# A change to a kernel

A Trainium2 kernel in Tile. Each change is traced through the code before it is run; then its result is given, and at the end why.

## The inputs

From the reference program:

~~~python
D_MODEL = 1024
BATCH = 1
SEQ = 512
DEPTH = 2
CTX_LEN = 256
GRID_W = 64
Q_BLOCK = 128
ROPE_THETA = 10000.0
EPS = 1e-6
F_GROUPS = 4
F_GROUP_DIM = 128
F_WIDTH = F_GROUPS * F_GROUP_DIM
MLA_HEADS = 8
MLA_Q_RANK = 256
MLA_KV_RANK = 256
MLA_NOPE_DIM = 64
MLA_ROPE_DIM = 32
MLA_QK_DIM = MLA_NOPE_DIM + MLA_ROPE_DIM
MLA_V_DIM = 64
MLA_WIDTH = MLA_HEADS * MLA_V_DIM
GQA_HEADS = 8
GQA_KV_HEADS = 2
GQA_GROUP = GQA_HEADS // GQA_KV_HEADS
GQA_HEAD_DIM = 64
GQA_WIDTH = GQA_HEADS * GQA_HEAD_DIM
GQA_KV_WIDTH = GQA_KV_HEADS * GQA_HEAD_DIM
N_BRANCHES = 3
D_FF = 4 * D_MODEL
N_MOD = 6
KV_COLS = MLA_KV_RANK + MLA_ROPE_DIM + 2 * GQA_KV_WIDTH
KV_SPLITS = (MLA_KV_RANK, MLA_KV_RANK + MLA_ROPE_DIM, MLA_KV_RANK + MLA_ROPE_DIM + GQA_KV_WIDTH)
REST_SPLITS = (F_WIDTH, F_WIDTH + MLA_Q_RANK, F_WIDTH + MLA_Q_RANK + GQA_WIDTH)
IN_COLS = KV_COLS + F_WIDTH + MLA_Q_RANK + GQA_WIDTH + N_BRANCHES * D_MODEL
kernel_name = "hybrid_fourier_mla_gqa_dit_prefix"
def setup_inputs(seed: int = 0) -> dict:
    key = jax.random.key(seed)
    ks = iter(jax.random.split(key, 32))
    def nrm(shape, scale):
        return jax.random.normal(next(ks), shape, jnp.float32) * scale
    def gain(shape):
        return 1.0 + nrm(shape, 0.02)
    L, D = DEPTH, D_MODEL
    beta = (8.0 * DEPTH) ** -0.25
    return {
        "x": nrm((BATCH, SEQ, D), 1.0),
        "c": nrm((BATCH, D), 1.0),
        "ctx": nrm((BATCH, CTX_LEN, D), 1.0),
        "c_ctx": nrm((D,), 1.0),
        "w_ada": nrm((L, D, N_MOD * D), 0.5 * D ** -0.5),
        "b_ada": nrm((L, N_MOD * D), 0.01),
        "w_in": nrm((L, D, IN_COLS), D ** -0.5),
        "b_gate": nrm((L, N_BRANCHES * D), 0.01),
        "mla_q_g": gain((L, MLA_Q_RANK)),
        "mla_kv_g": gain((L, MLA_KV_RANK)),
        "w_uq": nrm((L, MLA_Q_RANK, MLA_HEADS * MLA_QK_DIM), MLA_Q_RANK ** -0.5),
        "w_uk": nrm((L, MLA_KV_RANK, MLA_HEADS * MLA_NOPE_DIM), MLA_KV_RANK ** -0.5),
        "w_uv": nrm((L, MLA_KV_RANK, MLA_HEADS * MLA_V_DIM), MLA_KV_RANK ** -0.5),
        "gqa_q_g": gain((L, GQA_HEAD_DIM)),
        "gqa_k_g": gain((L, GQA_HEAD_DIM)),
        "w_fo": nrm((L, F_WIDTH, D), F_WIDTH ** -0.5),
        "w_mo": nrm((L, MLA_WIDTH, D), MLA_WIDTH ** -0.5),
        "w_go": nrm((L, GQA_WIDTH, D), GQA_WIDTH ** -0.5),
        "w_o": nrm((L, D, D), beta * D ** -0.5),
        "ln1_g": gain((L, D)),
        "ln1_b": nrm((L, D), 0.02),
        "w1": nrm((L, D, D_FF), D ** -0.5),
        "w2": nrm((L, D_FF, D), beta * D_FF ** -0.5),
        "ln2_g": gain((L, D)),
        "ln2_b": nrm((L, D), 0.02),
    }
def setup_inputs(seed=0):
    import zlib
    import numpy as np
    out = dict(_drawn_inputs(seed))
    spreads = {}
    factors = {'ctx': 8.0,
     'c_ctx': 5.103,
     'b_ada': 6.855,
     'b_gate': 8.0,
     'mla_q_g': 8.0,
     'mla_kv_g': 8.0,
     'w_uq': 8.0,
     'w_uk': 8.0,
     'w_uv': 2.696,
     'gqa_q_g': 8.0,
     'gqa_k_g': 8.0,
     'w_go': 2.734}
    for name, (base, spread) in spreads.items():
        noise = np.random.default_rng([zlib.crc32(name.encode()), seed]).standard_normal(out[name].shape)
        drawn = base * np.exp(spread * noise) if base else spread * noise
        out[name] = __import__('jax').numpy.asarray(drawn.astype(out[name].dtype))
    for name, factor in factors.items():
        out[name] = (out[name] * factor).astype(out[name].dtype)
    return out
~~~

## The kernel

This version passes the check below. Parts that the changes do not touch are left out, as marked.

~~~python
import itertools
import math
from contextlib import ExitStack
import numpy as np
import concourse.bass as bass
import concourse.tile as tile
from concourse import mybir
F32 = mybir.dt.float32
F32R = mybir.dt.float32r
AF = mybir.ActivationFunctionType
ALU = mybir.AluOpType
AXX = mybir.AxisListType.X
# ... lines 13 to 78 left out
    def at(self, part, k, sl=slice(None)):
# ... lines 80 to 84 left out
class Build:
# ... lines 86 to 91 left out
    def pool(self, es, name, bufs=1, space=None, side=None):
# ... lines 93 to 125 left out
    def two(self):
        return self.t(self.ps, [128, 2, 512], "two", bufs=2)
# ... lines 128 to 139 left out
    def unitsB(self, view, k0, nk, colpieces, scale=None, ahead=False):
# ... lines 141 to 143 left out
        for g in range(0, nk, kper):
# ... lines 145 to 151 left out
            if scale is not None:
                self.nc.gpsimd.tensor_tensor(r, r, scale.unsqueeze(1).to_broadcast([128, n, ncol]), op=ALU.mult)
# ... lines 154 to 190 left out
    def neg_mean(self, mu, rs):
        nb = self.t(self.sm, [128, 1], "nb", bufs=2)
        self.nc.vector.scalar_tensor_tensor(nb, mu, -1.0, rs, op0=ALU.mult, op1=ALU.mult)
        return nb
    def modulate(self, x, pool, cols, act, sl, quick, sums=None):
        nc = self.nc
        xn = self.t(pool, [128, D], "xn", bufs=2)
        if sums is None:
            mu, rs = self.ln_stats(x)
            nb = self.neg_mean(mu, rs)
        else:
            nm = self.t(self.sm, [128, 1], "nm", bufs=3)
            nc.vector.tensor_scalar_mul(nm, sums, -1.0 / (32 * D))
            rs = self.t(self.sm, [128, 1], "rs", bufs=3)
            nc.scalar.activation(xn, x, AF.Square, bias=nm, scale=1.0 / 32, accum_out=rs)
            nc.vector.tensor_scalar_add(rs, rs, EPS)
            nc.gpsimd.tensor_tensor(rs, rs, self.mhalf[:, 0:1], op=ALU.pow)
            nb = self.t(self.sm, [128, 1], "nb", bufs=2)
            nc.vector.scalar_tensor_tensor(nb, nm, 32.0, rs, op0=ALU.mult, op1=ALU.mult)
        yield
        nc.scalar.activation(xn, x, AF.Identity, bias=nb, scale=rs)
        yield
        if quick:
            ps = [self.two()[:, 0] for _ in range(2)]
        else:
            ps = self.two()
            ps = [ps[:, e] for e in range(2)]
        src = lambda j: ps[j // 4][:, (j % 4) * 128:(j % 4 + 1) * 128]
        for j in range(8):
            nc.tensor.transpose(src(j), xn[:, j * 128:(j + 1) * 128], self.ident)
        if quick:
            hs = [self.t(pool, [128, 4, 128], "h", bufs=2) for e in range(2)]
            for j in range(4):
                nc.vector.tensor_scalar(hs[1][:, j], src(4 + j), cols[:, 0, 4 + j:5 + j], cols[:, 1, 4 + j:5 + j], op0=ALU.mult, op1=ALU.add)
                nc.scalar.activation(hs[0][:, j], src(j), AF.Identity, bias=cols[:, 1, j:j + 1], scale=cols[:, 0, j:j + 1])
            hs = [(0, 4, hs[0]), (4, 8, hs[1])]
        else:
            h = self.t(pool, [128, 8, 128], "h", bufs=2)
            for j in range(8):
                nc.scalar.activation(h[:, j], src(j), AF.Identity, bias=cols[:, 1, j:j + 1], scale=cols[:, 0, j:j + 1])
            hs = [(0, 8, h)]
        yield
        for (k0, k1, hi), (_, _, lo) in zip(act.cols(0, sl), act.cols(1, sl)):
            for h0, h1, h in hs:
                a, b = max(h0, k0), min(h1, k1)
                if a >= b:
                    continue
                s, d = slice(a - h0, b - h0), slice(a - k0, b - k0)
                nc.scalar.copy(hi[:, d], h[:, s])
                (nc.vector if quick else nc.gpsimd).tensor_tensor(lo[:, d], h[:, s], hi[:, d].bitcast(F32), op=ALU.subtract)
    def skew(self, starts, start, newest=False, fill=iter(()), at=0):
        live = []
        i = r = 0
        while i < len(starts) or live:
            if i < len(starts) and r >= starts[i]:
                live.append(start(i))
                i += 1
            for g in live[::-1] if newest else list(live):
                if next(g, self) is self:
                    live.remove(g)
            if r >= at:
                next(fill, None)
            r += 1
    def silu(self):
        nc, A = self.nc, self.A
        cc = self.t(self.sm, [128, 2, 8], "cc", bufs=1)
        nc.sync.dma_start(cc[:, 0, :], A["c"][0].rearrange("(k p) -> p k", p=128))
        nc.scalar.dma_start(cc[:, 1, :], A["c_ctx"].rearrange("(k p) -> p k", p=128))
        s = self.t(self.sm, [128, 2, 8], "silu", bufs=1)
        nc.scalar.activation(s, cc, AF.Tanh, scale=0.5)
        nc.gpsimd.tensor_scalar_mul(cc, cc, 0.5)
        nc.vector.scalar_tensor_tensor(s, s, 1.0, cc, op0=ALU.add, op1=ALU.mult)
        self.s = s
    def start(self, hT):
        nc, A = self.nc, self.A
        with ExitStack() as es:
            lp = self.pool(es, "p1", side="right")
            self.silu()
            nc.scalar.dma_start(self.ident, A["ident"])
            xs = [self.t(lp, [128, D], "x", bufs=6) for _ in range(6)]
            bc = self.t(lp, [128, 2, 8], "bc")
            nc.scalar.dma_start(bc, A["b_ada"][0, 0:2048].rearrange("(u k p) -> p u k", p=128, u=2))
            sf = self.t(lp, [4, 2, 128], "self")
            nc.scalar.dma_start(sf, A["sel"])
            xT = [self.block([128, 8, 384], F32, small=True) for _ in range(2)]
            ada = self.w("w_ada", 0)
# ... lines 277 to 283 stand in the diff
                        w = ws[p, u, g] = self.t(lp, [128, 4, 256], "ada", bufs=self.NA)
                        c = u * D + p * 256
                        nc.sync.dma_start(w, ada[:, 4 * g:4 * g + 4, c:c + 256])
            def load_f(p):
                fs[p] = self.raw([(slice(None), F[:, 2 * p:2 * p + 2, OFF_F:OFF_CQ])], [128, 2, 512])
            def split_f(p):
                hi, lo = self.split(fs[p], [128, 2, 512])
                fs[p] = [(hi[:, k], lo[:, k]) for k in range(2)]
            def load_x(i):
                nc.sync.dma_start(xs[i], self.xrow(0, i))
            def sums(p, ps):
                rows_ps[p] = ps
                for u in range(2):
                    if (p, u) in self.ADAV:
                        continue
                    for g in range(2):
                        for k in range(4):
                            nc.tensor.matmul(ps[:2, u * 256:(u + 1) * 256], self.s[:, :, 4 * g + k], ws[p, u, g][:, k], start=(g == 0 and k == 0), stop=(g == 1 and k == 3))
                        yield
            def sums_v(p):
                for u in range(2):
                    if (p, u) not in self.ADAV:
                        continue
                    acc = accs[p, u] = [self.t(lp, [128, 256], f"macc{s}", bufs=2) for s in range(2)]
                    for k in range(8):
                        w = ws[p, u, k // 4][:, k % 4]
                        for s in range(2):
                            sc = self.s[:, s, k:k + 1]
                            if k == 0:
                                nc.vector.tensor_scalar_mul(acc[s], w, sc)
                            else:
                                nc.vector.scalar_tensor_tensor(acc[s], w, sc, acc[s], op0=ALU.mult, op1=ALU.add)
                        if k % 2:
                            yield
            def columns(p):
                v = [(p, u) in self.ADAV for u in range(2)]
                if not all(v):
                    r = self.t(lp, [2, 512], "mrow0", bufs=2)
                    c = slice(256 if v[0] else 0, 256 if v[1] else 512)
                    nc.vector.tensor_copy(r[:, c], rows_ps[p][:2, c])
                for u in range(2):
                    for e in range(2):
                        if v[u]:
                            for s in range(2):
                                nc.tensor.matmul(cols[:, s, u, 2 * p + e:2 * p + e + 1], accs[p, u][s][:, e * 128:(e + 1) * 128], self.onef, start=True, stop=True)
                            continue
                        o = u * 256 + e * 128
                        nc.tensor.matmul(cols[:, :, u, 2 * p + e], r[:, o:o + 128], self.ident[:2, :2], start=True, stop=True)
                k = slice(2 * p, 2 * p + 2)
                for s in range(2):
                    dst = self.mc[0][0][s]
                    nc.vector.tensor_add(dst[:, 1, k], cols[:, s, 0, k], bc[:, 0, k])
                    nc.vector.scalar_tensor_tensor(dst[:, 0, k], cols[:, s, 1, k], 1.0, bc[:, 1, k], op0=ALU.add, op1=ALU.add)
            def stats(i):
                ln[i] = self.ln_stats(xs[i])
            def norm(i):
                mu, rs = ln[i]
                nc.scalar.activation(xs[i], xs[i], AF.Identity, bias=self.neg_mean(mu, rs), scale=rs)
            def turn(i):
                ps = turned[i] = self.two()
                for j in range(8):
                    nc.tensor.transpose(ps[:, j // 4, (j % 4) * 128:(j % 4 + 1) * 128], xs[i][:, j * 128:(j + 1) * 128], self.ident)
            def keep(i):
                h, o = divmod(i, 3)
                nc.scalar.copy(xT[h][:, :, o * 128:(o + 1) * 128], turned[i].rearrange("p a (b c) -> p (a b) c", b=4))
            def mod(p, h):
                for j in (2 * p, 2 * p + 1):
                    v = self.t(lp, [128, 384], "h", bufs=4)
                    hi, lo = hT[h].at(0, j), hT[h].at(1, j)
                    for a, b, s in ((0, 384, 0),) if h == 0 else ((0, 128, 0), (128, 384, 1)):
# ... lines 354 to 360 stand in the diff
                    j = 2 * p + e
                    for i in range(3):
                        ts = self.where(i)[1]
                        x = [hT[h].at(q, j, ts) for q in range(2)]
                        for o, (a, b) in enumerate(((0, 0), (0, 1), (1, 0))):
                            nc.tensor.matmul(pre[3 * h + i], x[a], fs[p][e][b], start=(j == 0 and o == 0), stop=(j == 7 and o == 2))
            def all_of(g):
                for _ in g:
# ... lines 369 to 377 stand in the diff
            next(a)
            stats(0)
            stats(1)
            norm(0)
            next(a)
            turn(0)
            stats(2)
            norm(1)
            keep(0)
            next(a)
            turn(1)
            norm(2)
# ... lines 390 to 445 stand in the diff
            split_f(3)
            columns(3)
            mod(3, 0)
            products(2, 1)
            mod(3, 1)
            products(3, 0)
            products(3, 1)
            nc.vector.tensor_copy(self.sel, sf)
            nc.vector.tensor_copy(self.identr, self.ident)
        return pre
    def mod_chunk(self, l, q, streams, pool):
        nc, A = self.nc, self.A
        view = self.w("w_ada", l)
        acc = [self.t(pool, [128, 512], f"macc{s}", bufs=1) for s in range(streams)]
        for g in range(4):
            r = self.raw([(slice(None), view[:, 2 * g:2 * g + 2, q * 512:(q + 1) * 512])], [128, 2, 512])
            for k in range(2):
                for s in range(streams):
                    sc = self.s[:, s, 2 * g + k:2 * g + k + 1]
                    if g == 0 and k == 0:
                        nc.vector.tensor_scalar_mul(acc[s], r[:, k, :], sc)
                    else:
                        nc.vector.scalar_tensor_tensor(acc[s], r[:, k, :], sc, acc[s], op0=ALU.mult, op1=ALU.add)
            yield
        hl = [self.split(acc[s], [128, 512]) for s in range(streams)]
        b = self.raw([(slice(None), A["b_ada"][l, q * 512:(q + 1) * 512].unsqueeze(0))], [1, 512])
        yield
        for s in range(streams):
            ps = self.bank()
            self.chain(ps[:1, :], [(self.one[:, 0:1], x) for x in hl[s]])
            r = acc[s][0:1, :]
            nc.vector.tensor_add(r, ps[:1, :], b)
            nc.sync.dma_start(self.mods[l][s][q * 512:(q + 1) * 512].unsqueeze(0), r)
        yield
    def mod_chunks(self, l, qs, pool):
        for q, streams in qs:
            yield from self.mod_chunk(l, q, streams, pool)
    def load_cols(self, l, sub, s):
        nc = self.nc
        o = 3 * sub * D
        dst = self.mc[l][sub][s]
        m = self.mods[l][s]
        nc.sync.dma_start(dst[:, 1, :], m[o:o + D].rearrange("(k p) -> p k", p=128))
        nc.sync.dma_start(dst[:, 0, :], m[o + D:o + 2 * D].rearrange("(k p) -> p k", p=128))
        nc.vector.tensor_scalar_add(dst[:, 0, :], dst[:, 0, :], 1.0)
    def cfg(self, l):
        self.l = l
        if l == 0:
            self.T, self.NB, self.NH, self.NT = TALL, 384, 2, 6
        else:
            self.T, self.NB, self.NH, self.NT = SEQ, 512, 1, 4
        self.TPH = self.NB // 128
    def block(self, shape, dt=F32R, small=False):
        return self.t(self.hbB if small else self.hbA, shape, "hbB" if small else "hbA", dt)
    def where(self, i):
        h, o = divmod(i, self.TPH)
        return h, slice(o * 128, (o + 1) * 128)
    def halves(self):
        return [(h, slice(h * self.NB, (h + 1) * self.NB)) for h in range(self.NH)]
    def tile_list(self):
        return list(range(self.NT)) + ([4, 5] if self.l else [])
    def xrow(self, l, i):
        if l == 0:
            return self.A["x"][0, i * 128:(i + 1) * 128, :] if i < 4 else self.A["ctx"][0, (i - 4) * 128:(i - 3) * 128, :]
        return self.xs[i]
    def fourier(self, l, pre):
        nc, A = self.nc, self.A
        T = self.T
        W = 388 if l == 0 else 258
        with ExitStack() as es:
            fp = self.pool(es, f"f{l}", side="right")
            cd = self.t(fp, [128, 2, 256], "cd", F32R)
            cs = self.t(fp, [128, 2, 2, 2, 258], "cs", F32R)
            r = self.raw([(slice(None), A["dft_d"])], [128, 256])
            raws = [(cd, r)]
            for e in range(2):
                raws.append((cs[:, :, e], self.raw([(slice(None), A["dft_s"][:, e])], [128, 2, 258])))
            us = []
            for t in range(2):
                u = self.block([128, 2, 3 if l == 0 else 2, 512], small=True)
                p, q = (pre[t], pre[t + 2]) if l == 0 else pre[2 * t:2 * t + 2]
                x = self.t(fp, [128, 512], "fx", bufs=2)
                nc.scalar.copy(x, p)
                for e, op in enumerate((ALU.add, ALU.subtract)):
# ... lines 530 to 533 left out
                if l == 0:
                    self.split_to(u[:, 0, 2], u[:, 1, 2], pre[4 + t])
# ... lines 536 to 553 left out
            def group(g):
                ps = self.two()
# ... lines 556 to 565 left out
                pb, pa = self.bank(), self.bank()
                for v, p in ((1, pb), (0, pa)):
# ... lines 568 to 570 left out
                nc.scalar.copy(sb, pb[:, :W])
                f = self.t(fp, [128, T], "f", bufs=2)
                for n, o in ((SEQ, 0), (CTX, 258))[:2 if l == 0 else 1]:
                    m = n // 2
                    z = o and SEQ
                    nc.vector.tensor_sub(f[:, z:z + m + 1], pa[:, o:o + m + 1], sb[:, o:o + m + 1])
                    nc.vector.tensor_add(f[:, z + n - 1:z + m:-1], pa[:, o + 1:o + m], sb[:, o + 1:o + m])
                nc.sync.dma_start(self.oT[l][0][g], f)
            self.skew(range(4), group, newest=True)
    def small_proj(self, l, hT, es_mla, es_gqa):
# ... lines 581 to 592 left out
        with ExitStack() as es:
            tp = self.pool(es, f"sp{l}")
            def rope_tables(nm, scale):
# ... lines 596 to 602 left out
                nc.vector.tensor_tensor(tab[:, 0], rt[:, 0], gb(0, 64), op=ALU.mult)
                nc.vector.tensor_tensor(tab[:, 1, :, 0:32], rt[:, 1, :, 0:32], gb(32, 64), op=ALU.mult)
                nc.vector.tensor_tensor(tab[:, 1, :, 32:64], rt[:, 1, :, 32:64], gb(0, 32), op=ALU.mult)
# ... lines 606 to 612 left out
            def norm(src, ms):
                n = self.t(tp, [128, 256], "cn", bufs=2)
                nc.scalar.activation(n, src, AF.Identity, bias=0.0, scale=ms)
                return n
            def normT(n, gain, dst, i):
# ... lines 618 to 621 left out
                for c in range(2):
                    pc = p[:, c * 128:(c + 1) * 128]
                    nc.scalar.activation(dst[:, c, 0, s], pc, AF.Identity, bias=0.0, scale=gain[:, c:c + 1])
                    nc.vector.scalar_tensor_tensor(dst[:, c, 1, s], pc, gain[:, c:c + 1], dst[:, c, 0, s].bitcast(F32), op0=ALU.mult, op1=ALU.subtract)
# ... lines 626 to 629 left out
            def rope(pool_tag, kn, nh, cos, sin, i, bufs):
# ... lines 631 to 633 left out
                nc.gpsimd.tensor_tensor(a, kn, bc(cos, 0, 64), op=ALU.mult)
                nc.vector.tensor_tensor(b[:, :, 0:32], kn[:, :, 32:64], bc(sin, 0, 32), op=ALU.mult)
                nc.vector.tensor_tensor(b[:, :, 32:64], kn[:, :, 0:32], bc(sin, 32, 64), op=ALU.mult)
# ... lines 637 to 645 left out
            def ckv(units, tab, i):
# ... lines 647 to 650 left out
                n = norm(ps[:, 0:256], ms)
                return lambda: normT(n, kvg, ckvT, i)
            def kgvg(units, tab, i):
# ... lines 654 to 664 left out
                nc.vector.tensor_tensor(kn, ps[:, 32:160].rearrange("p (h d) -> p h d", h=2), ms.unsqueeze(2).to_broadcast([128, 2, 64]), op=ALU.mult)
                if i < 4:
                    a = self.t(tp, [128, 32], "kra", bufs=1)
                    b = self.t(tp, [128, 32], "krb", bufs=1)
                    nc.gpsimd.tensor_tensor(a, x, rk[:, 0, i, :], op=ALU.mult)
                    nc.gpsimd.tensor_tensor(b[:, 0:16], x[:, 16:32], rk[:, 1, i, 0:16], op=ALU.mult)
                    nc.gpsimd.tensor_tensor(b[:, 16:32], x[:, 0:16], rk[:, 1, i, 16:32], op=ALU.mult)
                    nc.gpsimd.tensor_tensor(x, a, b, op=ALU.add)
# ... lines 673 to 675 left out
                for e in range(2):
                    nc.gpsimd.tensor_tensor(kk[:, :, e, :], a, b, op=ALU.add)
# ... lines 678 to 686 left out
            def cq(units, tab, i):
# ... lines 688 to 691 left out
                n = norm(ps[:, 0:256], ms)
                return lambda: normT(n, qg, cqT, i)
            def queries(g):
                def f(units, tab, i):
# ... lines 696 to 700 left out
                    nc.vector.tensor_reduce(ms, sq, axis=AXX, op=ALU.add)
                    self.rstd(ms, 4)
                    kn = self.t(tp, [128, 4, 64], "qn", bufs=1)
                    nc.vector.tensor_tensor(kn, psv, ms.unsqueeze(2).to_broadcast([128, 4, 64]), op=ALU.mult)
# ... lines 705 to 738 left out
    def gates(self, l, hT, tp):
# ... lines 740 to 753 left out
        for j, unit, h, sl in order():
# ... lines 755 to 759 left out
            next(mods, None)
# ... lines 761 to 763 left out
    def interleave(self, a, na, b, nb):
        done = 0
        for i in range(na):
            next(a, None)
            while done * na < (i + 1) * nb:
                next(b, None)
# ... lines 770 to 772 left out
    def score_steps(self, hd):
# ... lines 774 to 776 left out
        def lat(i):
            ps = self.two()
# ... lines 779 to 784 left out
        def ctx():
            ps = self.two()
# ... lines 787 to 840 left out
    def branch_out(self, l, pool, b):
# ... lines 842 to 859 left out
        for h, sl in self.halves():
            o = rows(sl)
            for j in range(8):
# ... lines 863 to 877 left out
                nc.vector.scalar_tensor_tensor(g, g, 1.0, ps[:, :NB], op0=ALU.add, op1=ALU.mult)
                if b:
                    nc.gpsimd.tensor_tensor(g, g, y, op=ALU.add)
                store = lambda j=j, sl=sl, g=g: nc.sync.dma_start((self.yG if b else self.yF)[l][j][:, sl], g)
        store()
    def paced(self, gen, num, den):
        n = 0
        while True:
            n += num
            while n >= den:
                n -= den
                next(gen, None)
            yield
    def run_heads(self, heads, fill, then=None):
# ... lines 892 to 895 left out
        for n in range(len(heads) + 1):
# ... lines 897 to 904 left out
            while T or V or S:
# ... lines 906 to 908 left out
                next(fill, None)
                if not prev:
                    next(fill, None)
# ... lines 912 to 920 left out
    def normalise(self, l, branch, grp, rs, pairs):
# ... lines 922 to 924 left out
        p = self.two().rearrange("p a b -> p (a b)")
# ... lines 926 to 932 left out
        for q in range(2):
            pb = self.two()
            for h, sl in self.halves():
                self.chain(pb[:, h, :self.NB], [(self.sel[:, q, :], rr[h][0]), (self.sel[:, q, :], rr[h][1])])
            o = pairs[q]
            ov = o.rearrange("p (a b) -> p a b", a=self.NH)
            nc.vector.tensor_tensor(ov, ov, pb[:, :self.NH, :self.NB], op=ALU.mult)
# ... lines 940 to 960 left out
    def head(self, l, branch, grp, g, qf, kf, vf, prep):
# ... lines 962 to 964 left out
        class Head(dict):
            def __missing__(hd, key):
# ... lines 967 to 988 left out
    def mla(self, l, ap, fill):
        nc, A = self.nc, self.A
        T, NT, NB = self.T, self.NT, self.NB
        with ExitStack() as es:
# ... lines 993 to 1011 left out
            def prep(h):
# ... lines 1013 to 1027 left out
                for hf, s in self.halves():
# ... lines 1029 to 1034 left out
                    nc.vector.tensor_tensor(qs, ps[:, :NB], tq[:, e, s], op=ALU.mult)
# ... lines 1036 to 1050 left out
    def merge(self, l):
        nc, A = self.nc, self.A
        T, NB = self.T, self.NB
        M = [Act(*[self.block([128, 8, NB], small=(l == 0 and h == 1)) for _ in range(2)]) for h in range(self.NH)]
        with ExitStack() as es:
            tp = self.pool(es, f"mt{l}", side="right")
            gen = self.unitsM("w_mo", l)
            for jp in range(0, 8, 2):
                hi, lo = gen.next()
                for e in range(2):
# ... lines 1061 to 1065 left out
                    for h, sl in self.halves():
# ... lines 1067 to 1072 left out
                        nc.vector.scalar_tensor_tensor(g[:, sl], g[:, sl], 1.0, ps[:, :NB], op0=ALU.add, op1=ALU.mult)
# ... lines 1074 to 1076 left out
                        nc.vector.scalar_tensor_tensor(ml, y[:, sl], 0.5, mh.bitcast(F32), op0=ALU.mult, op1=ALU.subtract)
        return M
    def unitsM(self, name, l):
        b = self
        view = self.w(name, l)
        class G:
            j = 0
            def next(s):
                c = slice(s.j * 256, (s.j + 1) * 256)
                s.j += 1
                r = b.raw([(slice(None), view[:, :, c])], [128, 4, 256])
                return b.split(r, [128, 4, 256])
# ... lines 1089 to 1093 left out
    def ln_affine(self, x, g, b, st, spread=False, sums=None):
        nc = self.nc
        mu, rs = self.ln_stats(x, st)
        nc.vector.scalar_tensor_tensor(x, x, mu, g, op0=ALU.subtract, op1=ALU.mult)
        yield
        if spread:
            nc.scalar.activation(x, x, AF.Identity, bias=0.0, scale=rs)
            nc.gpsimd.tensor_tensor(x, x, b, op=ALU.add)
        elif sums is not None:
            nc.vector.scalar_tensor_tensor(x, x, rs, b, op0=ALU.mult, op1=ALU.add, accum_out=sums)
        else:
            for c in (slice(0, 512), slice(512, 1024)):
                nc.vector.scalar_tensor_tensor(x[:, c], x[:, c], rs, b[:, c], op0=ALU.mult, op1=ALU.add)
    def sums(self, on):
        return self.t(self.sm, [128, 1], "sums", bufs=3) if on else None
# ... lines 1109 to 1114 left out
    def out_proj(self, l, M, rp, lp):
# ... lines 1116 to 1124 left out
        pre = []
# ... lines 1126 to 1140 left out
        def part(i, ch):
# ... lines 1142 to 1151 left out
            nc.vector.tensor_tensor(r[:, c], ps, gms[-1][:, c], op=ALU.mult)
            nc.vector.scalar_tensor_tensor(r[:, c], xh, ALPHA, r[:, c], op0=ALU.mult, op1=ALU.add)
            self.half_stats(r, sts[i], ch)
        def tile(i):
# ... lines 1156 to 1166 left out
            sums = self.sums(i in self.MO)
            yield from self.ln_affine(r, g1, b1, sts[i], sums=sums)
# ... lines 1169 to 1172 left out
            yield from self.modulate(r, lp, self.mc[l][1][0 if i < 4 else 1], hT[h], ts, i == NT - 1, sums)
        def first():
            for unit in self.early:
                ps = self.bank()
                self.chain(ps[:, :n], self.termsA(unit, hT[0], slice(0, n)))
                pre.append(ps)
# ... lines 1179 to 1184 left out
        return hT, pre
    def mlp(self, l, hT, pre, rp, lq):
# ... lines 1187 to 1199 left out
        for g in range(NGRP):
# ... lines 1201 to 1204 left out
            def w1(j, unit, h, n0, n, ps=None):
# ... lines 1206 to 1210 left out
                nc.vector.scalar_tensor_tensor(a[:, :n], ps[:, :n], 0.0, a[:, :n], op0=ALU.max, op1=ALU.mult)
                self.split_to(U[h][:, j, 0, n0:n0 + n], U[h][:, j, 1, n0:n0 + n], a[:, :n])
                if g:
                    next(mods, None)
            if g == 0:
                us = self.early
                for h, n0, n in [(h, 0, NB) for h in range(2)] if self.NH == 2 else [(0, 0, 256), (0, 256, 256)]:
                    for j, unit in enumerate(us):
                        w1(j, unit, h, n0, n, pre.pop(0) if pre else None)
                for j, unit in enumerate(self.unitsA(v1, len(us) * 128, gcf - len(us)), len(us)):
                    for h in range(self.NH):
                        w1(j, unit, h, 0, NB)
            else:
                for j, unit in enumerate(self.unitsA(v1, g * gcf * 128, gcf)):
                    for h in range(self.NH):
                        w1(j, unit, h, 0, NB)
            if g == NGRP - 2:
                for i in range(0, NT, 4):
                    gm = self.t(lq, [128, D], "gm", bufs=1 if l else 2)
                    nc.sync.dma_start(gm, self.mods[l][i // 4][5 * D:6 * D].partition_broadcast(128))
                    gms.append(gm)
                n = NT // self.NH
                x1 = [self.block([128, n, D], F32, small=(l == 0)) for _ in range(self.NH)]
                for i in range(NT):
                    nc.sync.dma_start(x1[i // n][:, i % n], self.x1[l][i])
            if g < NGRP - 1:
                for ch in range(2):
                    c = slice(ch * 512, (ch + 1) * 512)
                    units = {ch: self.unitsB(v2, g * gcf, gcf, [(ch * 512, (ch + 1) * 512)])}
                    for i in range(NT):
                        ps = self.bank()
                        self.chain(ps, w2_terms(U, units, i, ch))
                        if i % 2:
                            next(mods, None)
                        if g == 0:
                            nc.scalar.copy(acc[i][:, c], ps)
                        else:
                            nc.vector.tensor_add(acc[i][:, c], acc[i][:, c], ps)
                        if g == NGRP - 2 and ch == 1:
                            nc.gpsimd.tensor_tensor(acc[i], acc[i], gms[i // 4], op=ALU.mult)
                            nc.vector.scalar_tensor_tensor(acc[i], x1[i // n][:, i % n], ALPHA, acc[i], op0=ALU.mult, op1=ALU.add)
            if g == NGRP - 3:
                for _ in mods:
                    pass
                if l == 0:
                    self.early = [self.unitsB(self.w("w_in", 1), 0, 8, [(OFF_F, OFF_F + 256)], ahead=True)]
        es.close()
        return acc, U, w2_terms, gcf, gms
    def mlp_end(self, l, acc, U, w2_terms, gcf, gms, lp, after, fill):
        nc, A = self.nc, self.A
        NT = self.NT
        v2 = self.w("w2", l)
        g2, b2 = self.affine_rows(lp, "ln2_g", l), self.affine_rows(lp, "ln2_b", l)
        one = NT == 4
        units = {ch: self.unitsB(v2, (NGRP - 1) * gcf, gcf, [(ch * 512, (ch + 1) * 512)], gms[0][:, ch * 512:(ch + 1) * 512] if one else None) for ch in range(2)}
        def tile(i):
            r = acc[i]
            n = 256 if one and i == NT - 1 else 512
            st = self.t(self.sm, [128, 4, 6], "st4", bufs=2)
            for x in range(D // n):
                c = slice(x * n, (x + 1) * n)
                ch, o = divmod(x * n, 512)
                ps = self.bank()
                self.chain(ps[:, :n], w2_terms(U, units, i, ch, slice(o, o + n)))
                if one:
                    nc.vector.tensor_add(r[:, c], r[:, c], ps[:, :n])
                else:
                    t = self.t(lp, [128, 512], "yg", bufs=2)
                    nc.vector.tensor_tensor(t, ps, gms[i // 4][:, c], op=ALU.mult)
                    (nc.vector if i in self.QA else nc.gpsimd).tensor_tensor(r[:, c], r[:, c], t, op=ALU.add)
                nc.vector.bn_stats(st[:, x], r[:, c])
            yield
            sums = self.sums(not one and i in self.ME)
            yield from self.ln_affine(r, g2, b2, st[:, :D // n], one and i < NT - 1, sums)
            yield from after(i, r, sums)
        self.skew(range(NT), tile, fill=fill, at=5)
        for _ in fill:
            pass
    def run(self):
        tc, nc, A = self.tc, self.nc, self.A
        es = self.es
        self.NW = 5
# ... lines 1293 to 1299 stand in the diff
        self.QA = (2, 3, 4, 5)
        cp = self.pool(es, "const")
        self.sm = self.pool(es, "small")
        self.wp = self.pool(es, "w")
        self.ps = self.pool(es, "ps", space=PSUM)
        dp = self.pool(es, "dram", space=DRAM)
        self.ident = self.t(cp, [128, 128], "ident")
        self.identr = self.t(cp, [128, 128], "identr", F32R)
        self.mhalf = self.t(cp, [128, 8], "mhalf")
        nc.gpsimd.memset(self.mhalf, -0.5)
        self.onef = self.t(cp, [128, 1], "onef")
        nc.gpsimd.memset(self.onef, 1.0)
        self.one = self.t(cp, [128, 2], "one", F32R)
        nc.vector.tensor_scalar_mul(self.one, self.mhalf[:, 0:2], -2.0)
        self.sel = self.t(cp, [4, 2, 128], "sel", F32R)
        mc = self.t(cp, [128, 2, 2, 2, 2, 8], "mc")
        self.mc = [[[mc[:, l, u, s] for s in range(2)] for u in range(2)] for l in range(2)]
        dt = lambda shape, nm: self.t(dp, shape, nm)
        self.mods = [[dt([6 * D], f"md{l}{s}") for s in range(2)] for l in range(2)]
        T = [TALL, SEQ]
        self.oT = [[dt([4, 128, T[l]], f"oT{l}{b}") for b in range(3)] for l in range(2)]
        self.gT = [dt([24, 128, T[l]], f"gT{l}") for l in range(2)]
        self.yF = [dt([8, 128, T[l]], f"yF{l}") for l in range(2)]
        self.yG = [dt([8, 128, T[l]], f"yG{l}") for l in range(2)]
        self.x1 = [[dt([128, D], f"x1{l}{i}") for i in range(T[l] // 128)] for l in range(2)]
        self.xs = [dt([128, D], f"xs{i}") for i in range(4)]
        hb_es = ExitStack()
        self.cfg(0)
        self.hbB = self.pool(es, "hbB", bufs=2)
        self.hbA = self.pool(hb_es, "hbA0", bufs=4)
        hT = [Act(self.block([128, 8, 384]), self.block([128, 8, 384])) for _ in range(2)]
        with self.tc.manual_schedule():
            pre = self.start(hT)
        for l in range(DEPTH):
            self.cfg(l)
            self.fourier(l, pre)
            if l:
                exf.close()
            em, eg = ExitStack(), ExitStack()
            with ExitStack() as e2:
                gtp = self.pool(e2, f"gt{l}")
                nt = len(self.tile_list())
                gates = self.gates(l, hT, gtp)
                self.interleave(self.small_proj(l, hT, em, eg), 2 * nt + 3 * self.NT, gates, 24 * self.NH - self.LATE)
                heads = self.gqa_heads(l)
                first_scores = heads[0]["scores"] = self.score_steps(heads[0])
                for _ in range(4):
                    first_scores.pop(0)()
                    next(gates, None)
                for _ in gates:
                    pass
            with ExitStack() as ea:
                ap = self.ap = self.pool(ea, f"at{l}")
                steps, calls = 32 * self.NH, 9 * (7 if l == 0 else 6)
                fill = self.branch_out(l, ap, 0)
                self.run_heads(heads, self.paced(fill, steps, calls), lambda: self.mla_weights(l))
                eg.close()
                fill = itertools.chain(fill, self.branch_out(l, ap, 2))
                self.mla(l, ap, self.paced(fill, steps - self.KEEP, calls))
                for _ in fill:
                    pass
            em.close()
            M = self.merge(l)
            if l == 0:
                for s in range(2):
                    self.load_cols(0, 1, s)
            else:
                self.load_cols(1, 1, 0)
            self.NX = 2 if l == 0 else 4
            ex = ExitStack()
            self.wx = self.pool(ex, f"wx{l}", side="right")
            er = ExitStack()
            rp = self.pool(er, f"rows{l}", bufs=self.NT, side="right")
            with ExitStack() as e2:
                lp = self.pool(e2, f"op{l}", side="right")
                hT, pre = self.out_proj(l, M, rp, lp)
            lq = self.pool(er, f"lq{l}", side="right")
            acc, U, w2t, gcf, gms = self.mlp(l, hT, pre, rp, lq)
            e2 = ExitStack()
            lp = self.pool(e2, f"le{l}", side="right")
            if l == 0:
# ... lines 1381 to 1383 left out
                def after(i, r, sums):
# ... lines 1385 to 1393 left out
                    yield from self.modulate(r, lp, self.mc[1][0][0 if i < 4 else 1], act, slice(j * 128, (j + 1) * 128), i in self.QK, sums)
            else:
                def after(i, r, sums):
# ... lines 1397 to 1400 left out
            pre = []
            def begin():
                for x in range(2):
                    if x:
                        self.early.append(self.unitsB(self.w("w_in", 1), 0, 8, [(OFF_F + 256, OFF_CQ)]))
                    for i in range(4):
                        if i % 2 == 0:
                            pre.append(self.bank())
                        act, s = nxt["h"][0], slice(i * 128, (i + 1) * 128)
                        ts = self.termsB(lambda k: (act.at(0, k, s), act.at(1, k, s)), self.early[x])
                        self.chain(pre[-1][:, i % 2 * 256:(i % 2 + 1) * 256], ts[0::3] + ts[1::3] + ts[2::3])
# ... lines 1412 to 1439 left out
~~~

## The check

Each version is built for the chip and then run in the instruction-level simulator with its race detector on. The run must end, and the outputs must be finite and agree with the reference within bounds. A version can fail by a data race, a semaphore race, a deadlock, NaN or inf, wrong values, a read of memory that it has not written, or a refusal by the build. The simulator fills memory that was never written with NaN and refuses most reads of bytes that still belong to an earlier tile. Tile gives a tile its slot at its first write; tiles of one tag take their slots in the order in which the code first writes them, while other ready work may be reordered; a deadlock over slots is found when the kernel is built.

## Change 1, to the kernel above

~~~diff
--- before.py
+++ after.py
@@ -277,7 +277,7 @@
             F = self.w("w_in", 0)
             ws, fs, rows_ps, accs, ln, turned = {}, {}, {}, {}, {}, {}
             def load(p, after=()):
-                for u in range(2):
+                for u in sorted(range(2), key=lambda u: (p, u) not in self.ADAV):
                     for g in range(2):
                         if (u, g) in after:
                             load_x(after[u, g])
@@ -354,7 +354,7 @@
                         m = self.mc[0][0][s]
                         x = xT[h][:, j, a:b]
                         nc.scalar.activation(hi[:, a:b], x, AF.Identity, bias=m[:, 1, j:j + 1], scale=m[:, 0, j:j + 1])
-                        (nc.vector if j % 2 else nc.gpsimd).tensor_scalar(v[:, a:b], x, m[:, 0, j:j + 1], m[:, 1, j:j + 1], op0=ALU.mult, op1=ALU.add)
+                        nc.gpsimd.tensor_scalar(v[:, a:b], x, m[:, 0, j:j + 1], m[:, 1, j:j + 1], op0=ALU.mult, op1=ALU.add)
                     nc.vector.tensor_sub(lo, v, hi.bitcast(F32))
             def products(p, h):
                 for e in range(2):
@@ -369,9 +369,9 @@
                     pass
             load(0, {(0, 0): 0, (0, 1): 1, (1, 0): 2})
             load_f(0)
-            load(1)
             for i in range(3, 6):
                 load_x(i)
+            load(1)
             load_f(1)
             a = sums(0, self.bank())
             cols = self.bank()[:, 0:32].rearrange("p (s u j) -> p s u j", s=2, u=2)
@@ -390,56 +390,55 @@
             keep(1)
             all_of(a)
             turn(2)
+            stats(3)
             keep(2)
             columns(0)
             split_f(0)
             mod(0, 0)
             load(2)
             load_f(2)
+            norm(3)
+            stats(4)
             pre = [self.bank() for _ in range(3)]
             products(0, 0)
-            a = sums(1, self.two()[:, 0])
-            v = sums_v(1)
-            stats(3)
-            next(v, None)
-            stats(4)
-            norm(3)
-            next(a, None)
-            next(v, None)
             stats(5)
             norm(4)
+            v = sums_v(1)
+            next(v)
+            norm(5)
             turn(3)
             keep(3)
-            next(a, None)
-            norm(5)
             turn(4)
             keep(4)
-            next(a, None)
+            p1 = self.two()
             turn(5)
             keep(5)
-            all_of(a)
+            mod(0, 1)
             all_of(v)
+            pa, pb = self.two(), self.two()
+            pre += [pa[:, 0], pa[:, 1], pb[:, 0]]
+            products(0, 1)
+            all_of(sums(1, p1[:, 0]))
             load(3)
             load_f(3)
-            pa, pb = self.two(), self.two()
-            pre += [pa[:, 0], pa[:, 1], pb[:, 0]]
-            mod(0, 1)
+            split_f(1)
             columns(1)
-            products(0, 1)
             mod(1, 0)
-            split_f(1)
+            v = sums_v(2)
+            next(v)
+            next(v)
             mod(1, 1)
+            all_of(sums(2, pb[:, 1]))
             products(1, 0)
+            all_of(v)
+            split_f(2)
+            columns(2)
+            mod(2, 0)
+            v = sums_v(3)
+            next(v)
+            next(v)
+            mod(2, 1)
             products(1, 1)
-            all_of(sums_v(2))
-            all_of(sums(2, pb[:, 1]))
-            columns(2)
-            split_f(2)
-            mod(2, 0)
-            mod(2, 1)
-            v = sums_v(3)
-            next(v, None)
-            next(v, None)
             all_of(sums(3, pb[:, 1]))
             products(2, 0)
             all_of(v)
@@ -1293,7 +1292,7 @@
         self.KEEP = 8
         self.LATE = 3
         self.NA = 8
-        self.ADAV = {(1, 0), (2, 0), (2, 1), (3, 0)}
+        self.ADAV = {(1, 1), (2, 1), (3, 1)}
         self.MO = (0, 1, 2, 3, 4, 5)
         self.ME = (0, 1, 2, 3, 4, 5)
         self.QK = (5,)
~~~

### Trace

1. The diff, hunk by hunk.
   - `load`: `u` is sorted so that pairs in `ADAV` load first. It touches the order of writes to tag "ada" (`bufs=self.NA`, 8).
   - `mod`: the `v[:, a:b]` write now always runs on gpsimd; tag "h", `bufs=4`.
   - `load(1)` moves behind the `load_x(3..5)` loop.
   - Main body: `stats`, `norm`, `turn`, `keep`, `sums`, `sums_v`, `split_f`, `columns`, `mod` and `products` are reordered. Tags touched include "two", "ada", "macc0/1", "mrow0" and the raw/split tags. `p1 = self.two()` is new and `sums(1, ...)` now targets `p1[:, 0]`.
   - `ADAV` becomes `{(1, 1), (2, 1), (3, 1)}`.

2. The sorted load. For p=0 no pair is in `ADAV`, so all keys are True and the sort is stable: u = 0, 1, and the `after` keys (0,0), (0,1), (1,0) are met as before. For p=1 the keys are True for u=0 and False for u=1, so u=1 loads first. Every `ws[p, u, g]` is still filled. The order of slots changes only within one p.

3. Do the 8 "ada" slots suffice? Each load takes 4 tiles: load(0) and load(1) fill 8. load(2) needs load(0)'s four, whose readers are `sums(0)`, finished by `all_of(a)` before it. load(3) needs load(1)'s four, read by `sums_v(1)` (u=1, done at `all_of(v)`) and `sums(1)` (u=0). Both are written ahead of load(3), so this tag has no backwards wait of its own.

4. `mod` on gpsimd. The operands are `v` (tag "h" in SBUF), `xT` (SBUF block) and `self.mc` (SBUF). The Trainium skill's PSUM page bars GpSimd from PSUM only; nothing here is in PSUM. The following `tensor_sub(lo, v, hi...)` on vector reads `v` through a tracked dependency. Closed.

5. `ADAV` consumers, p=1: `v = [False, True]`, so in `columns` `c = slice(0, 256)` and `r[:, 0:256]` is copied from `rows_ps[1][:2, 0:256]`. `sums(1, ps)` skips u=1 and writes u=0, columns 0:256, with 8 matmuls per trip. In the u loop, u=0 reads `r[:, 0:128]` and `r[:, 128:256]`; u=1 reads `accs[1, 1]`. Everything read is named and written. p=2 and p=3 have the same shape, and `columns(0)` has neither half in `ADAV`, so it copies all 512.

6. Generator counts. `sums_v(p)` yields at k = 1, 3, 5, 7 for u=1 only: 4 yields. One `next(v)` for p=1 and two each for p=2 and p=3 raise no StopIteration; `all_of(v)` runs the rest. "macc0/1" have `bufs=2` and each p takes one tile per s, read by `columns(p)` before the tile two later is needed. `ln[3..5]` are each set by `stats` before `norm`: stats 3, norm 3, stats 4, stats 5, norm 4, norm 5.

7. The PSUM tag "two": `return self.t(self.ps, [128, 2, 512], "two", bufs=2)`. One partition of the tile is 2 × 512 × 4 = 4096 bytes, two banks; two slots, four banks. Its tiles in the order of first writes, new version:
   - turn(0), turn(1), turn(2): each read by its `keep`.
   - turn(3) with keep(3), turn(4) with keep(4).
   - `p1 = self.two()` is a call only, with no write, so it takes no slot.
   - turn(5) takes a slot and keep(5) is its last reader.
   - `pa, pb = self.two(), self.two()`, again no slot.
   - `products(0, 1)` writes `pre[3 * h + i]`, h=1, i = 0, 1, 2: `pre[3]` = `pa[:, 0]`, `pre[4]` = `pa[:, 1]`, `pre[5]` = `pb[:, 0]`. Here pa and pb take both slots, after turn(4) and turn(5) have been released.
   - `all_of(sums(1, p1[:, 0]))` writes p1 for the first time: it needs a third slot.

8. Can p1 get a slot? Question: is pa or pb released before that write? Both hold accumulators: `start=(j == 0 and o == 0), stop=(j == 7 and o == 2)`, so they are written again in `products(1, 1)`, `products(2, 1)` and `products(3, 1)`, and `pre` is returned to `fourier`, which reads `pre[t]`, `pre[t + 2]` and `pre[4 + t]`. `pb[:, 1]` is also used by `sums(2, ...)` and `sums(3, ...)`. Neither is free until fourier's reads.

9. Does the write of p1 perhaps precede that need? `products(1, 1)` needs `hT[1]` at j = 2, 3 from `mod(1, 1)`, which needs `self.mc[0][0][s]` columns 2:4 from `columns(1)`. `columns(1)` copies `rows_ps[1]`, which is p1, written by `sums(1, ...)`. So p1 waits for pa or pb to be released, their release waits for `products(1, 1)` and later, and that waits for p1. The cycle is closed.

10. Could reordering break it? Tiles of one tag are first written in code order, so p1 cannot be placed ahead of pa and pb. Were slots counted by the order of the calls instead, p1 and turn(5) would hold both, pa would follow turn(5), and pb in `products(0, 1)` would wait for p1's last read in `columns(1)`; the code writes `sums(1)` after `products(0, 1)`, so that order meets a wait on a later instruction too. Does `sums(1)` perhaps write nothing? (1, 0) is not in `ADAV`, so 8 matmuls go to p1. In the old text `sums(1, ...)` had its "two" tile first written before turn(3), and `columns(1)`, its reader, stood ahead of `products(0, 1)`; the new order removes exactly that.

11. Remaining places. `split_f(1)` still follows `load_f(3)`, as many unsplit raws as before the change (the raw tag's depth is left out). `sums(2, pb[:, 1])` and `sums(3, pb[:, 1])` share pb with `pb[:, 0]` but in a different bank: bytes 2048 to 4095 of the tile, so `start` there clears another bank's bits, per the Trainium skill's PSUM page. `columns(2)` reads before `sums(3)` overwrites. The one-bank tiles (sums(0), cols, three of `pre`) keep their order.

12. Weighing. Legality of operands, "ada" slots, names and generator counts close. The slot cycle over tag "two" among pa, pb and p1 holds on every schedule and is met when the kernel is built, before any value is computed. The forecast is a deadlock over slots found by the build.

Verdict before the run: it deadlocks (chance of passing: 3 in 100).

### Result

The version deadlocked.

~~~text
DeadlockException: Deadlock detected!
Tile two_110_363 (needed by I-418, InstMatmult from kernel.py::301) is waiting for a slot of tag 'two' of pool 'ps' (bufs=2); all of that tag's slots are held by two_114_398, two_115_399.
Tile ada_118_430 (needed by I-431, InstDMACopy from kernel.py::286) is waiting for a slot of tag 'ada' of pool 'p1' (bufs=8); all of that tag's slots are held by ada_116_426, ada_117_428, ada_61_164, ada_62_166, ada_89_281, ada_90_283, ada_91_285, ada_92_287.
If the tiles on a line above must be live at the same time, raise bufs= for their tag or give some of them another tag.
  line 1436, in kernel: program(nc, arrays)
  line 1428, in program: with tile.TileContext(nc) as tc:
~~~

## Trying a fix

Steps 7 to 9 found it: tag 'two' has bufs=2; pa and pb (two_114_398, two_115_399) hold both slots when I-418 of `sums(1, p1[:, 0])` needs two_110_363. The message's ada line follows: load(3) needs slots of load(1) that `sums(1, ...)` must read first. The row needs space already held; `pb[:, 1]` is free.

~~~diff
--- before.py
+++ after.py
@@ -411,5 +411,4 @@
             turn(4)
             keep(4)
-            p1 = self.two()
             turn(5)
             keep(5)
@@ -419,5 +418,5 @@
             pre += [pa[:, 0], pa[:, 1], pb[:, 0]]
             products(0, 1)
-            all_of(sums(1, p1[:, 0]))
+            all_of(sums(1, pb[:, 1]))
             load(3)
             load_f(3)
~~~

Only pa and pb remain after turn(5), so both slots suffice. `sums(1)` writes the second bank of pb, away from `pre[5]`; `columns(1)` copies it before `sums(2)` overwrites it, and load(3) then finds load(1) read. The risk is a fault hidden so far: `split_f(2)` now precedes `products(1, 1)`, so two splits live together, yet splits 2 and 3 already did in the passing version. A pass is likely. Chance of passing: 88 in 100.

The patched version passed the check.

The run confirms that the build now finds a slot for every "two" tile and that the values agree; the patched version was not run on a chip. The patch cures the fault for the check, and every reordering of the change stays. It gives up only the separate tile: the sums of p=1 share `pb` with `pre[5]`, as those of p=2 and p=3 do. No further place needs mending. No run tested a single hunk alone.

## Why change 1 failed

Tile gives a slot at a tile's first write, a rule stated in the check's text, so the call `p1 = self.two()` reserved nothing.

Before the change, the "two" tile of `sums(1, ...)` was written and read by `columns(1)` before `products(0, 1)` opened the long-lived accumulators. Its slot was therefore free by the time `pa` and `pb` needed both.

On a chip. The build stops while the instructions are being ordered, so no program exists and nothing reaches a chip.

The trace in hindsight. The forecast was right. Steps 7 to 9 decided it, and they hold.

Step 3's "this tag has no backwards wait of its own" stands: the "ada" wait in the message follows from the "two" cycle.

Step 10's "the code writes `sums(1)` after `products(0, 1)`" is right, but its alternative by call order was not run.

The message settles the doubt over slot order: the tile that waits has the lowest number of the three named "two" tiles, yet the other two hold the slots. Step 11's raw-tag depth rested on left-out lines; the patched version shows no deadlock there.

To carry over. When a change moves the first write of a PSUM tile behind the first writes of long-lived accumulators of the same tag, count the slots in first-write order, not call order, and check whether the accumulators' release depends on the late tile.
